# A change to a kernel

A Trainium2 kernel in raw Bass for eight cores. Each change is traced through the code before it is run; then its result is given, and at the end why.

## The reference

~~~python
import jax, jax.numpy as jnp
from jax import lax
import numpy as np
D_MODEL = 1024
BATCH = 8
SEQ = 8192
DEPTH = 1
DEC_BATCH = 32
DEC_SEQ = 2048
PAST_LEN = 128
MIX_WIDTH = D_MODEL
W_A = MIX_WIDTH // 2
W_B = MIX_WIDTH - W_A
HEAD_DIM = 64
N_HEADS_A = W_A // HEAD_DIM
N_HEADS_B = W_B // HEAD_DIM
CONV_A = 3
CONV_B = 31
RMS_EPS = 1e-6
LN_EPS = 1e-5
IN_COLS = 4 * W_A + 3 * W_B
SPLITS = (W_A, 2 * W_A, 3 * W_A, 4 * W_A, 4 * W_A + W_B, 4 * W_A + 2 * W_B)
kernel_name = "hybrid_gated_conv_conformer_encoder"
def rmsnorm(x, g):
    xf = x.astype(jnp.float32)
    y = xf * lax.rsqrt(jnp.mean(xf * xf, axis=-1, keepdims=True) + RMS_EPS)
    return (y * g.astype(jnp.float32)).astype(x.dtype)
def dwconv(x, w):
    k = w.shape[0]
    pad = k // 2
    return lax.conv_general_dilated(
        x, w[:, None, :].astype(x.dtype), window_strides=(1,), padding=[(pad, pad)],
        dimension_numbers=("NWC", "WIO", "NWC"), feature_group_count=x.shape[-1])
def head_layernorm(x, g, b):
    bsz, L, _ = x.shape
    xf = x.astype(jnp.float32).reshape(bsz, L, N_HEADS_B, HEAD_DIM)
    mu = jnp.mean(xf, axis=-1, keepdims=True)
    var = jnp.mean(jnp.square(xf - mu), axis=-1, keepdims=True)
    y = ((xf - mu) * lax.rsqrt(var + LN_EPS)).reshape(bsz, L, W_B)
    return (y * g.astype(jnp.float32) + b.astype(jnp.float32)).astype(x.dtype)
def mixer_layer(x, c, norm_g, w_ada, b_ada, w_in, conv_a_w, conv_b_w, conv_b_b, ln_g, ln_b, w_out):
    mod = jax.nn.silu(c) @ w_ada + b_ada
    shift, scale, gate = jnp.split(mod, 3, axis=-1)
    h = rmsnorm(x, norm_g) * (1.0 + scale[:, None, :]) + shift[:, None, :]
    p = h @ w_in
    a_in, a_b, a_c, a_z, b_v, b_g, b_z = jnp.split(p, SPLITS, axis=-1)
    y_a = a_b * dwconv(a_c * a_in, conv_a_w) * jax.nn.silu(a_z)
    u = b_v * jax.nn.sigmoid(b_g)
    u = dwconv(u, conv_b_w) + conv_b_b
    y_b = jax.nn.silu(head_layernorm(u, ln_g, ln_b)) * jax.nn.silu(b_z)
    y = jnp.concatenate([y_a, y_b], axis=-1) @ w_out
    return x + gate[:, None, :] * y
def run_trunk(x, c, norm_g, w_ada, b_ada, w_in, conv_a_w, conv_b_w, conv_b_b, ln_g, ln_b, w_out, final_g):
    for l in range(DEPTH):
        x = mixer_layer(x, c, norm_g[l], w_ada[l], b_ada[l], w_in[l], conv_a_w[l],
                        conv_b_w[l], conv_b_b[l], ln_g[l], ln_b[l], w_out[l])
    return rmsnorm(x, final_g)
def setup_inputs(seed: int = 0) -> dict:
    key = jax.random.key(seed)
    ks = jax.random.split(key, 16)
    f32 = jnp.float32
    D = D_MODEL
    x_prompt = jax.random.normal(ks[0], (BATCH, SEQ, D), f32)
    x_sample = jax.random.normal(ks[1], (DEC_BATCH, DEC_SEQ, D), f32)
    c_prompt = jax.random.normal(ks[2], (BATCH, D), f32)
    c_sample = jax.random.normal(ks[3], (DEC_BATCH, D), f32)
    norm_g = 1.0 + 0.02 * jax.random.normal(ks[4], (DEPTH, D), f32)
    w_ada = jax.random.normal(ks[5], (DEPTH, D, 3 * D), f32) * (D ** -0.5)
    b_ada = 0.02 * jax.random.normal(ks[6], (DEPTH, 3 * D), f32)
    w_in = jax.random.normal(ks[7], (DEPTH, D, IN_COLS), f32) * (D ** -0.5)
    conv_a_w = jax.random.normal(ks[8], (DEPTH, CONV_A, W_A), f32) * (CONV_A ** -0.5)
    conv_b_w = jax.random.normal(ks[9], (DEPTH, CONV_B, W_B), f32) * (CONV_B ** -0.5)
    conv_b_b = 0.02 * jax.random.normal(ks[10], (DEPTH, W_B), f32)
    ln_g = 1.0 + 0.02 * jax.random.normal(ks[11], (DEPTH, W_B), f32)
    ln_b = 0.02 * jax.random.normal(ks[12], (DEPTH, W_B), f32)
    w_out = jax.random.normal(ks[13], (DEPTH, MIX_WIDTH, D), f32) * (MIX_WIDTH ** -0.5)
    final_g = 1.0 + 0.02 * jax.random.normal(ks[14], (D,), f32)
    return {"x_prompt": x_prompt, "x_sample": x_sample, "c_prompt": c_prompt, "c_sample": c_sample,
            "norm_g": norm_g, "w_ada": w_ada, "b_ada": b_ada, "w_in": w_in,
            "conv_a_w": conv_a_w, "conv_b_w": conv_b_w, "conv_b_b": conv_b_b,
            "ln_g": ln_g, "ln_b": ln_b, "w_out": w_out, "final_g": final_g}
def reference(x_prompt, x_sample, c_prompt, c_sample, norm_g, w_ada, b_ada, w_in,
              conv_a_w, conv_b_w, conv_b_b, ln_g, ln_b, w_out, final_g):
    y_prompt = run_trunk(x_prompt, c_prompt, norm_g, w_ada, b_ada, w_in, conv_a_w,
                         conv_b_w, conv_b_b, ln_g, ln_b, w_out, final_g)
    y_sample = run_trunk(x_sample, c_sample, norm_g, w_ada, b_ada, w_in, conv_a_w,
                         conv_b_w, conv_b_b, ln_g, ln_b, w_out, final_g)
    return (y_prompt, y_sample)
~~~

## The kernel

This version passes the check below. Parts that the changes do not touch are left out, as marked.

~~~python
import contextlib
import numpy as np
import concourse.bass as bass
import concourse.mybir as mybir
from concourse.bass_utils import run_bass_kernel_spmd
F32 = mybir.dt.float32
BF16 = mybir.dt.bfloat16
AF = mybir.ActivationFunctionType
ALU = mybir.AluOpType
D = 1024
NT = 512
WA_ = 512
# ... lines 13 to 19 left out
PH = 8
MT = 1024
SH = 5
class Tracker:
# ... lines 24 to 39 left out
    def _sem(self, key):
        if key not in self.sems:
            self.nsem += 1
            self.sems[key] = self.stack.enter_context(self.nc.semaphore("sm%d" % self.nsem))
            self.count[key] = 0
        return self.sems[key]
    def _need(self, eng, evs):
# ... lines 47 to 53 left out
        for k, v in need.items():
            if self.waited[eng].get(k, 0) >= v:
                continue
            self.waited[eng][k] = v
            sem = self.sems[k]
            self.streams[eng].append(lambda e, sem=sem, v=v: e.wait_ge(sem, v))
    def _deps(self, eng, reads, writes):
# ... lines 61 to 73 left out
    def op(self, eng, fn, reads=(), writes=(), signal=True):
        self._touch(reads, writes)
        self._need(eng, self._deps(eng, reads, writes))
        self.pending[eng].append((tuple(reads), tuple(writes)))
        if signal:
            self.count[eng] += 1
            v = self.count[eng]
            sem = self.sems[eng]
            self.streams[eng].append(lambda e, fn=fn, sem=sem: fn(e).then_inc(sem, 1))
            ev = (eng, v)
            for rs, ws in self.pending[eng]:
# ... lines 85 to 89 left out
            self.pending[eng] = []
        else:
            self.streams[eng].append(lambda e, fn=fn: fn(e))
    def dma(self, eng, fn, reads=(), writes=(), semkey=None):
        self._touch(reads, writes)
        self._sem(semkey)
        self._need(eng, self._deps(eng, reads, writes))
# ... lines 97 to 99 left out
        self.streams[eng].append(lambda e, fn=fn, sem=sem: fn(e).then_inc(sem, 16))
# ... lines 101 to 117 left out
class Ring:
# ... lines 119 to 129 left out
    def unpin(self, key):
        self.pinned.discard(key[1])
def build_nc(seq_tiles=SEQ_TILES):
    nseq = len(seq_tiles)
    ntiles = sum(seq_tiles)
    nmac = ntiles // 2
    mac_seq, mac_first, mac_last, mac_halo = [], [], [], []
    nb = 0
    for s, n in enumerate(seq_tiles):
        for t in range(n // 2):
# ... lines 140 to 144 left out
            else:
                mac_halo.append(nb)
                nb += 1
    HC = 16 * nb
    nc = bass.Bass("TRN2", target_bir_lowering=False)
    x_d = nc.dram_tensor("x", [ntiles * NT, D], F32, kind="ExternalInput").ap()
    cT_d = nc.dram_tensor("cT", [D, nseq], F32, kind="ExternalInput").ap()
    ng_d = nc.dram_tensor("ngT", [128, 8], F32, kind="ExternalInput").ap()
    wada_d = nc.dram_tensor("w_ada", [D, 3 * D], F32, kind="ExternalInput").ap()
    badaT_d = nc.dram_tensor("b_adaT", [128, 24], F32, kind="ExternalInput").ap()
    bgate_d = nc.dram_tensor("b_gate", [nseq, D], F32, kind="ExternalInput").ap()
    win_d = nc.dram_tensor("w_in", [D, INC], F32, kind="ExternalInput").ap()
    ca_d = nc.dram_tensor("caT", [128, 4 * KA], F32, kind="ExternalInput").ap()
    wt_d = nc.dram_tensor("wtap", [128, 32 * SH * PH], F32, kind="ExternalInput").ap()
    cbb_d = nc.dram_tensor("cbb", [1, 512], F32, kind="ExternalInput").ap()
    lng_d = nc.dram_tensor("lngT", [128, 4], F32, kind="ExternalInput").ap()
    lnb_d = nc.dram_tensor("lnbT", [128, 4], F32, kind="ExternalInput").ap()
    wout_d = nc.dram_tensor("w_out", [D, D], F32, kind="ExternalInput").ap()
    fg_d = nc.dram_tensor("fg", [1, D], F32, kind="ExternalInput").ap()
    y_d = nc.dram_tensor("y", [ntiles * NT, D], F32, kind="ExternalOutput").ap()
    gate_d = nc.dram_tensor("gate_scratch", [nseq, D], F32).ap()
    u_d = nc.dram_tensor("u_scratch", [2, 512, PH, 128], BF16).ap()
    uh_d = nc.dram_tensor("uh_scratch", [512, PH, 2 * max(nb, 1)], BF16).ap()
# ... lines 168 to 171 left out
    with contextlib.ExitStack() as st:
# ... lines 173 to 181 left out
        VH = sb("VH", [128, 32, 2 * max(nb, 1)], BF16)
# ... lines 183 to 185 left out
        t1H = sb("t1H", [128, 4, max(nb, 1)], BF16)
# ... lines 187 to 189 left out
        BR = Ring("br", [sb("br%d" % i, [128, PH, 128], BF16) for i in range(2)], T)
# ... lines 191 to 251 left out
        def win_round(n, eng="gpsimd"):
            blk, kh = win_order[n]
            st_, keys = win_st[n % 3]
            T.op(eng, lambda e: e.tensor_copy(out=w_in_sb[:, 4 * kh:4 * kh + 4, blk * NT:(blk + 1) * NT], in_=st_.rearrange("p (k c) -> p k c", k=4)),
                 reads=keys, writes=[("w_in", blk, kh)])
        wo_st = {}
        def wo_load(n):
# ... lines 259 to 262 left out
        def wo_mul(n, eng="gpsimd"):
            kc, c = divmod(n, 4)
            w, wkey = wo_st.pop(n)
            T.op(eng, lambda e: e.tensor_tensor(out=w_out_sb[:, kc, c * 256:(c + 1) * 256], in0=w[:], in1=gate_bc[:, c * 256:(c + 1) * 256], op=ALU.mult),
                 reads=[wkey, "gate_bc"], writes=[("w_out", kc, c)])
            WS.unpin(wkey)
        wob = scT[:].rearrange("p k s -> p (k s)").bitcast(BF16)
        def wg_mul(n):
# ... lines 271 to 274 left out
            WS.unpin(wkey)
# ... lines 276 to 278 left out
        def wg_steps(s):
            steps = [lambda: load_gate(s)] + [lambda n=n: wo_load(n) for n in range(3)]
            for n in range(32):
                steps.append(lambda n=n: wg_mul(n))
                steps.append(lambda n=n: wg_store(s, n))
                steps.append(lambda n=n: wo_load(n + 3) if n + 3 < 32 else None)
# ... lines 285 to 291 left out
        def a_load(i, subs=range(4), after=()):
            m, q = divmod(i, 2)
            for sub in subs:
                xbuf, xkey = XB.next(pin=True)
                T.dma("sync", lambda e, xbuf=xbuf, r=4 * q + sub: e.dma_start(out=xbuf[:, 0:D], in_=x_v[m, r]),
                      reads=list(after), writes=[xkey], semkey=("xl", xkey[1]))
                a_bufs[sub] = (xbuf, xkey)
# ... lines 299 to 306 left out
        def a_scale(xbuf, xkey, dst, dkey, c, np_=128, eng="scalar"):
            if eng == "scalar":
# ... lines 309 to 314 left out
            XB.unpin(xkey)
# ... lines 316 to 318 left out
        def xbar(i, sub):
            hT = hTb[i % 2]
            T.dma("sync", lambda e: e.dma_start_transpose(out=hT[:, :, sub * 128:(sub + 1) * 128], in_=xs[:, sub, 0:D]),
                  reads=[("xs", sub)], writes=[("hTs", i % 2, sub)], semkey=("xt", i % 2, sub))
        def h_mod(i, kc, eng="scalar"):
            hT, s = hTb[i % 2], mac_seq[i // 2]
            r, w = [("hTs", i % 2, sub) for sub in range(4)] + ["gsT", "shT"], [("hT", i % 2, kc)]
            if eng == "scalar":
# ... lines 327 to 331 left out
        def turn_tile(i):
            hT, s = hTb[i % 2], mac_seq[i // 2]
            for kc in range(8):
                pb, pkey = PB.next()
                pt = pb[:].bitcast(BF16)
                for sub in range(4):
                    pe_transpose(xs[:, sub, kc * 128:(kc + 1) * 128], ("xs", sub), 128, pt, pkey, sub * 128, sub == 3)
# ... lines 339 to 346 left out
        a_load(0)
        for sub in range(4):
            xbuf, xkey = a_bufs[sub]
            c = a_square(xbuf, [xkey], xs[:, sub, 0:D + 1], ("xs", sub))
            a_scale(xbuf, xkey, xs[:, sub, 0:D], ("xs", sub), c, eng="gpsimd")
        mbank, mbkey = PB.next(pin=True)
        for kc in range(8):
# ... lines 354 to 367 left out
            if kc >= 4:
                for k2 in (2 * kc - 8, 2 * kc - 7):
                    pb, pkey = PB.next()
                    pt = pb[:].bitcast(BF16)
                    for sub in range(4):
                        pe_transpose(xs[:, sub, k2 * 128:(k2 + 1) * 128], ("xs", sub), 128, pt, pkey, sub * 128, sub == 3)
# ... lines 374 to 379 left out
        PB.unpin(mbkey)
# ... lines 381 to 393 left out
        TP.unpin(mkey)
        TP.unpin(ifkey)
# ... lines 396 to 404 left out
        a_load(1)
# ... lines 406 to 410 left out
        def halo_load():
            for c0 in range(0, nb, 8):
                xbuf, xkey = XB.next(pin=True)
                nrow = 16 * min(8, nb - c0)
                xn, xnkey = XN.next(pin=True)
                bs = [(m, b) for m, b in enumerate(mac_halo) if b is not None and c0 <= b < c0 + 8]
# ... lines 417 to 426 left out
        def halo_turn():
            for k2 in range(8):
                pb, pkey = PB.next()
                pt = pb[:].bitcast(BF16)
                for n, (c0, nrow, xbuf, xkey, xnf, xnkey, keys) in enumerate(hal):
# ... lines 432 to 434 left out
            for c0, nrow, xbuf, xkey, xnf, xnkey, keys in hal:
                XN.unpin(xnkey)
            segs = {}
            for m, b in enumerate(mac_halo):
# ... lines 439 to 449 left out
        wc_stage = [(w[:], [("wc", n)]) for n, w in enumerate(WC.bufs)]
# ... lines 451 to 461 left out
        def wc_build(h, eng):
            w, keys = wc_stage[h] if h < 5 else wc_stage[h - 5]
            T.op(eng, lambda e: e.tensor_tensor(
                out=w.rearrange("p (a c) -> p a c", c=16), in0=taps(h).unsqueeze(2).to_broadcast([128, 160, 16]),
                in1=mask[:].unsqueeze(1).to_broadcast([128, 160, 16]), op=ALU.mult), reads=(gbkeys if h < 5 else [wt2[1]]) + ["mask"], writes=keys)
            wc_slot[h] = (w, keys, None)
# ... lines 468 to 475 left out
        def gate_load(kc, after=()):
            gate_st[kc] = mod_load(kc, 2, pin=True, after=after)
        def gate_piece(kc):
            if kc == 0:
                gate_st["bank"] = PB.next(pin=True)
                gate_st["bias"] = TP.next(pin=True)
                bb, bk = gate_st["bias"]
                for q in range(4):
                    T.dma("sync", lambda e, q=q: e.dma_start(out=bb[32 * q:32 * q + nseq, 0:256], in_=bgate_d[:, q * 256:(q + 1) * 256]),
                          writes=[(bk, q)] + ([bk] if q == 0 else []), semkey=("gb", q))
            bank, bkey = gate_st["bank"]
            xbuf, xkey = gate_st[kc]
            for q in range(4):
                T.op("tensor", lambda e, q=q: e.matmul(
                    bank[32 * q:32 * q + 32, 0:256], lhsT=scT[:, kc, :], rhs=xbuf[:, q * 256:(q + 1) * 256],
                    start=(kc == 0), stop=(kc == 7), tile_position=(0, 32 * q)),
                    reads=["scT", xkey], writes=[bkey], signal=(q == 3))
            XB.unpin(xkey)
            if kc == 7:
                bb, bk = gate_st["bias"]
                for q in range(4):
                    T.op("vector", lambda e, q=q: e.tensor_tensor(out=bb[32 * q:32 * q + nseq, 0:256], in0=bank[32 * q:32 * q + nseq, 0:256],
                                                                  in1=bb[32 * q:32 * q + nseq, 0:256], op=ALU.add),
                         reads=[bkey, bk, (bk, q)], writes=[(bk, q)])
                    T.dma("sync", lambda e, q=q: e.dma_start(out=gate_d[:, q * 256:(q + 1) * 256], in_=bb[32 * q:32 * q + nseq, 0:256]),
                          reads=[bk, (bk, q)], writes=[("gate_d", q)], semkey=("st_gate", q))
                TP.unpin(bk)
                PB.unpin(bkey)
        def load_gate(s):
            T.dma("sync", lambda e: e.dma_start(out=gate_bc[:], in_=gate_d[s:s + 1, :].partition_broadcast(128)),
                  reads=[("gate_d", q) for q in range(4)], writes=["gate_bc"], semkey="ld_gate")
        def mm1(i, col0, n=NT):
# ... lines 508 to 516 left out
            for kc in range(8):
                T.op("tensor", lambda e, bank=bank, kc=kc: e.matmul(bank[:, 0:n], lhsT=w_in_sb[:, kc, col0:col0 + 128], rhs=hT[:, kc, 0:n],
                                                                    start=(kc == 0), stop=(kc == 7)),
                     reads=[("w_in", blk, kc // 4), ("hT", i % 2, kc)] + ([("hTs", i % 2, sub) for sub in range(4)] if kc == 7 else []),
# ... lines 521 to 541 left out
        KIND = {"glu": (5, 4, AF.Tanh, 0.5), "a1": (0, 2, AF.Copy, 1.0), "a2": (3, 1, AF.Silu, 1.0)}
        def second(kind, i, j, t, tkey, bank, bkey):
            if kind == "glu":
                u_mul(j, t, tkey, bank, bkey)
            elif kind == "a1":
# ... lines 547 to 550 left out
        def pair_half(kind, i, j, h):
            ba, bb_, func, scale = KIND[kind]
            bank, bkey = mm1(i, (bb_ if h else ba) * NT + j * 128)
            if h == 0:
                t, tkey = half[kind] = TP.next(pin=True)
                act_to(t, tkey, bank, bkey, func, scale)
            else:
                t, tkey = half.pop(kind)
                second(kind, i, j, t, tkey, bank, bkey)
                TP.unpin(tkey)
        def pair(kind, i, j):
            pair_half(kind, i, j, 0)
            pair_half(kind, i, j, 1)
        def pair_all(kind, i, mid=None):
            ba, bb_, func, scale = KIND[kind]
# ... lines 566 to 573 left out
            for j in range(4):
                bank, bkey = mm1(i, bb_ * NT + j * 128)
                t, tkey = held[j]
                second(kind, i, j, t, tkey, bank, bkey)
                TP.unpin(tkey)
        def halo_pair(kind, j):
            ba, bb_, func, scale = KIND[kind]
            if True:
                bank, bkey = mm1(None, ba * NT + j * 128, HC)
                t, tkey = TP.next()
                act_to(t, tkey, bank, bkey, func, scale, HC)
                bank2, bkey2 = mm1(None, bb_ * NT + j * 128, HC)
                if kind == "glu":
                    uh, uhkey = halo_u
                    T.op("vector", lambda e, j=j, t=t, bank2=bank2: e.scalar_tensor_tensor(
                        out=uh[:, j * HC:(j + 1) * HC].rearrange("p (s n) -> p n s", s=PH), in0=t[:, 0:HC].rearrange("p (n s) -> p n s", s=PH),
                        scalar=1.0, in1=bank2[:, 0:HC].rearrange("p (n s) -> p n s", s=PH), op0=ALU.add, op1=ALU.mult),
                        reads=[tkey, bkey2], writes=[(uhkey, j)] + ([uhkey] if j == 0 else []))
                    T.dma("sync", lambda e, j=j: e.dma_start(out=uh_d[j * 128:(j + 1) * 128],
                                                             in_=uh[:, j * HC:(j + 1) * HC].rearrange("p (s n) -> p s n", s=PH)),
                          reads=[uhkey, (uhkey, j)], writes=[("uhd", j)], semkey=("uh", j))
                else:
                    T.op("vector", lambda e, j=j, t=t, bank2=bank2: e.tensor_tensor(
                        out=t1H[:, j, :], in0=bank2[:, 0:HC].rearrange("p (b t) -> p b t", t=16)[:, :, 0],
                        in1=t[:, 0:HC].rearrange("p (b t) -> p b t", t=16)[:, :, 0], op=ALU.mult),
                        reads=[tkey, bkey2], writes=["t1H"])
        def halo_back():
            for j in range(4):
                T.dma("sync", lambda e, j=j: e.dma_start(out=VH[:, 8 * j:8 * j + 8, :],
                                                         in_=uh_d[j * 128:(j + 1) * 128].rearrange("(g c) s n -> (c s) g n", c=16)),
                      reads=[("uhd", j)], writes=[("VH", j)], semkey=("vh", j))
# ... lines 605 to 609 left out
        def v_left(m):
            if mac_first[m]:
                T.op("gpsimd", lambda e: e.memset(V[:, :, 0:2], 0.0), writes=["Vl"])
            else:
                T.op("gpsimd", lambda e: e.tensor_copy(out=V[:, :, 0:2], in_=V[:, :, 128:130]), reads=[("V", j) for j in range(4)], writes=["Vl"])
        def v_right(m):
            b = mac_halo[m]
            if b is None:
                T.op("gpsimd", lambda e: e.memset(V[:, :, 130:132], 0.0), writes=["Vr"])
            else:
                T.op("gpsimd", lambda e: e.tensor_copy(out=V[:, :, 130:132], in_=VH[:, :, 2 * b:2 * b + 2]), reads=[("VH", j) for j in range(4)], writes=["Vr"])
# ... lines 621 to 635 left out
        def conv(m, h):
# ... lines 637 to 645 left out
            if wkey is not None:
                WC.unpin(wkey)
# ... lines 648 to 658 left out
            def evac():
# ... lines 660 to 665 left out
                PB.unpin(bkey)
# ... lines 667 to 674 left out
            def var():
                T.op("vector", lambda e: e.reduce_sum(out=ls[:, 2, :], in_=sqb[0][:].rearrange("p (r c) -> p r c", r=PH), axis=mybir.AxisListType.X),
                     reads=[sqb[1], lskey], writes=[lskey])
                SQ.unpin(sqb[1])
            def scale():
# ... lines 680 to 690 left out
                TP.unpin(ob[1])
                LS.unpin(lskey)
            steps = [evac, lambda: (mean(), centre()) and None, square, var, scale]
            if h % 2 == 1:
                got = []
                def turn():
                    if len(BR.pinned) == len(BR.bufs):
                        return False
                    got.extend(BR.next(pin=True))
# ... lines 700 to 703 left out
                    XN.unpin(xnkey)
                    return None
                tts = {}
                def swish(q):
                    def f():
# ... lines 709 to 716 left out
                        if q == 1:
                            BR.unpin(brkey)
                        return None
                    return f
                def gated(q):
                    def f():
# ... lines 723 to 727 left out
                        TP.unpin(ttkey)
# ... lines 729 to 758 left out
        def conv_a(m, q, j, eng="vector"):
            box = []
            tr = [("t1", j, q), "t1h0" if q == 0 else "t1h1", "caT"]
            tv = t1[:, j, q].rearrange("p r n -> p (r n)")
            def tap0():
                if spare(TP) < 2:
                    return False
                box.extend(TP.next(pin=True))
                acc, akey = box
                T.op(eng, lambda e: e.tensor_scalar(out=acc, in0=tv[:, 0:NT], scalar1=caT[:, j * KA:j * KA + 1], scalar2=None, op0=ALU.mult),
                     reads=tr, writes=[akey])
            def tap(k):
                acc, akey = box
                T.op(eng, lambda e, k=k: e.scalar_tensor_tensor(out=acc, in0=tv[:, k * 128:k * 128 + NT],
                                                                     scalar=caT[:, j * KA + k:j * KA + k + 1],
                                                                     in1=acc, op0=ALU.mult, op1=ALU.add),
                     reads=tr + [akey], writes=[akey])
            def gate():
                acc, akey = box
                gv, gkey = gated_rows(0, m, q, j)
                T.op(eng, lambda e: e.tensor_tensor(out=gv, in0=acc, in1=gv, op=ALU.mult),
                     reads=[akey, gkey], writes=[gkey])
                ready.add((0, m, q, j))
                TP.unpin(akey)
            lnq.append([tap0, lambda: tap(1), lambda: tap(2), gate])
        d_bufs = {}
        def d_load(m, q, sub):
            xbuf, xkey = XB.next(pin=True)
            T.dma("sync", lambda e: e.dma_start(out=xbuf[:, 0:D], in_=x_v[m, 4 * q + sub]), writes=[xkey], semkey=("xl", xkey[1]))
            d_bufs[(m, q, sub)] = (xbuf, xkey)
        fin = []
        def d_group(m, q, n):
            sub, h = divmod(n, 2)
            r = 4 * q + sub
            bank, bkey = PB.next()
            for kc in range(8):
                assert (kc // 4, m, q, kc % 4) in ready
                gv, gkey = gated_rows(kc // 4, m, q, kc % 4)
                T.op("tensor", lambda e, kc=kc, gv=gv: e.matmul(
                    bank[:], lhsT=gv[:, sub * 128:(sub + 1) * 128], rhs=w_out_sb[:, kc, h * NT:(h + 1) * NT],
                    start=(kc == 0), stop=(kc == 7)),
                    reads=[gkey, ("w_out", kc, 2 * h), ("w_out", kc, 2 * h + 1)], writes=[bkey], signal=(kc == 7))
            tick()
            xbuf, xkey = d_bufs[(m, q, sub)]
            T.op("vector", lambda e: e.tensor_tensor(out=xbuf[:, h * NT:(h + 1) * NT], in0=bank[:], in1=xbuf[:, h * NT:(h + 1) * NT], op=ALU.add),
                 reads=[bkey, xkey], writes=[xkey])
            if h == 1:
                c = cur["e"] % 8
                cur["e"] += 1
                jb, jkey = TP.next()
                T.op("scalar", lambda e: e.activation(out=TPT[jkey[1]][:].bitcast(BF16)[:, 0:D + 1], in_=xbuf[:], func=AF.Square, scale=1.0 / 32, accum_out=ssE[:, c:c + 1]),
                     reads=[xkey, "xeps"], writes=[jkey, ("ssE", c)])
                fin.append((xbuf, xkey, m, r, c))
        fin2 = []
        def d_pow():
            xbuf, xkey, m, r, c = fin.pop(0)
            T.op("gpsimd", lambda e: e.tensor_tensor(out=rsE[:, c:c + 1], in0=ssE[:, c:c + 1], in1=mhalf[:, 0:1], op=ALU.pow),
                 reads=[("ssE", c), "mhalf"], writes=[("rsE", c)])
            fin2.append((xbuf, xkey, m, r, c))
        def d_finish():
            xbuf, xkey, m, r, c = fin2.pop(0)
            T.op("vector", lambda e: e.scalar_tensor_tensor(out=xbuf[:, 0:D], in0=xbuf[:, 0:D], scalar=rsE[:, c:c + 1], in1=fg_bc[:],
                                                            op0=ALU.mult, op1=ALU.mult),
                 reads=[xkey, ("rsE", c), "fg_bc"], writes=[xkey])
            stq.append((xbuf, xkey, m, r))
        stq = []
        def y_store():
            xbuf, xkey, m, r = stq.pop(0)
            T.dma("sync", lambda e: e.dma_start(out=y_v[m, r], in_=xbuf[:, 0:D]),
                  reads=[xkey], writes=[("ydram", xkey[1])], semkey=("xst", xkey[1]))
            XB.unpin(xkey)
        def last_of_seq(m):
            return mac_last[m] and m + 1 < nmac
        def a_next(i, n):
            if n < 4:
                xbuf, xkey = a_bufs[n]
                a_bufs[n] = (xbuf, xkey, a_square(xbuf, [xkey], xs[:, n, 0:D + 1], ("xs", n)))
            if 1 <= n < 5:
                xbuf, xkey, c = a_bufs[n - 1]
                a_scale(xbuf, xkey, xs[:, n - 1, 0:D], ("xs", n - 1), c)
            if 2 <= n < 6 and i > 2:
# ... lines 840 to 846 stand in the diff
            pm = m - 1
            for f in ev.get(lo - 1, ()):
                f()
            order = list(range(lo, 36))
            if i == 1:
                order = PERIOD_1
            if i == ntiles - 1:
                order = list(range(16)) + list(range(32, 36)) + list(range(24, 32))
            for g in order:
                if g < 8:
                    j, h = divmod(g, 2)
                    pair_half("glu", i, j, h)
                elif g < 16:
                    j, h = divmod(g - 8, 2)
                    pair_half("a1", i, j, h)
                elif g < 24:
                    if pm >= 0:
                        d_group(pm, q, g - 16)
                elif g < 32:
                    j, h = divmod(g - 24, 2)
                    pair_half("a2", i, j, h)
                elif g < 36:
                    zb(i, g - 32)
                else:
                    zb(i - 1, g - 40)
                for f in ev.get(g, ()):
                    f()
        def events(i):
            m, q = divmod(i, 2)
            pm = m - 1
            nxt = i + 1 if i + 1 < ntiles else None
            last = i == ntiles - 1
            ev = {}
            def at(g, f, *a):
                ev.setdefault(g, []).append(lambda: f(*a))
            if q == 1 and i > 1:
                at(-1, v_left, m)
                at(-1, v_right, m)
                at(-1, t1_rows1, m)
            for j in range(4):
                if i > 1:
                    at(2 * j + 1, u_store, i, j)
                    if q == 1:
                        at(2 * j + 5, v_load, m, j)
            if q == 1 and i > 1:
                at(15, t1_rows0, m)
            if q == 1:
                cg = LAST if last else CONV if i > 1 else CONV_0
                if i > 1:
# ... lines 896 to 902 stand in the diff
                for n in range(6):
                    at(1 + 2 * n, a_next, nxt, n)
                for n in range(8):
                    at(24 + n, h_mod, nxt, n)
            if pm >= 0:
                for sub in range(4):
                    if last:
                        continue
                    at((-1, -1, 9, 11)[sub], d_load, pm, q, sub)
                    at(18 + 2 * sub, d_pow)
                    at(20 + 2 * sub, d_finish)
                    at(22 + 2 * sub, y_store)
                if q == 1 and last_of_seq(pm) and not last:
                    for k in range(4):
                        at(25 + 2 * k, wg_load, mac_seq[m], k)
                if q == 0:
                    for j in range(4):
                        at(2 * j, conv_a, pm, 0, j)
                        at(25 + 2 * j, conv_a, pm, 1, j)
            if last:
                for j in range(4):
                    at(32 + j, conv_a, m, 0, j)
                    at(25 + 2 * j, conv_a, m, 1, j)
            if i + 2 < ntiles and i > 0:
                for sub in range(4):
                    at((27, 29, 31, 33)[sub] if pm >= 0 else 32 + sub, a_load, i + 2, (sub,))
            return ev
        halo_u = BR.next(pin=True)
        halo_u = (halo_u[0][:].rearrange("p r c -> p (r c)"), halo_u[1])
        halo_load()
        for n in range(5, 8):
            win_round(n)
            win_load(n + 3)
        pair_all("glu", 0)
        for j in range(4):
            u_store(0, j)
        pair_all("a1", 0)
        for n in range(5):
            a_next(1, n)
        halo_scale()
        for n in range(8, 14):
            win_round(n)
            if n + 3 < 14:
                win_load(n + 3)
        turn_tile(1)
        for j in range(4):
            pair("glu", 1, j)
            u_store(1, j)
            if j < 3:
                wc_build(j, "vector")
        if nb:
            halo_turn()
        for j in range(4):
            v_load(0, j)
        taps_keep()
        wc_build(3, "gpsimd")
# ... lines 959 to 1013 stand in the diff
        for p, f, *a in wo_ev:
            if p < 24:
                ev.setdefault(P[p], []).append(lambda f=f, a=a: f(*a))
        period(1, ev, 8)
        bg = [f for s in range(1, nseq) for f in wg_steps(s)]
        bg_slots = 36 * (seq_tiles[0] - 2)
        bg_at = [3 * 36 + n * bg_slots // max(len(bg), bg_slots) for n in range(len(bg))]
        for i in range(2, ntiles):
            ev = events(i)
            for f, t in zip(bg, bg_at):
                if t // 36 == i:
                    ev.setdefault(t % 36, []).append(f)
            if i == 2:
                for p, f, *a in wo_ev:
                    if p >= 24:
                        ev.setdefault(p - 24, []).append(lambda f=f, a=a: f(*a))
            period(i, ev)
        m = nmac - 1
        rows = [(m - 1, 1)] * (m > 0) + [(m, 0), (m, 1)]
        loads = [(a, b, sub) for a, b in rows for sub in range(4)]
        while stq:
            y_store()
        for _ in range(6):
            d_load(*loads.pop(0))
        k = 0
        for a, b in rows:
            if a == m and b == 0:
                while lnq:
                    tick()
            for n in range(8):
                d_group(a, b, n)
                if k >= 2 and k % 2 == 0:
                    d_pow()
                if k >= 4 and k % 2 == 0:
                    d_finish()
                if k >= 5 and k % 2 == 1:
                    y_store()
                    if loads:
                        d_load(*loads.pop(0))
                k += 1
            if a == m - 1 and last_of_seq(a):
                for n in range(4):
                    wg_load(mac_seq[m], n)
        d_pow()
        while fin2:
            d_finish()
            y_store()
        while stq:
            y_store()
        T._need("sync", [(k, v) for k, v in T.count.items() if isinstance(k, tuple) and k[0] == "xst"])
        T.emit()
    return nc
def _core_inputs(k, x_prompt, x_sample, c_prompt, c_sample, shared):
    xs4 = x_sample[4 * k:4 * k + 4].reshape(-1, D)
    x = np.concatenate([x_prompt[k], xs4], axis=0)
    cT = np.ascontiguousarray(np.concatenate([c_prompt[k][None], c_sample[4 * k:4 * k + 4]], axis=0).T)
    m = {"x": np.ascontiguousarray(x, dtype=np.float32), "cT": cT.astype(np.float32)}
    m.update(shared)
    return m
def _wtap(w):
    out = np.zeros((16, PH, 32, SH, PH), np.float32)
    wg = w.reshape(KB, 32, 16)
    for s in range(PH):
        for m in range(SH):
            for r in range(PH):
                tap = PH * (m - 2) + s - r + 15
                if 0 <= tap < KB:
                    out[:, s, :, m, r] = wg[tap].T
    return np.ascontiguousarray(out.reshape(128, 32 * SH * PH))
def _shared(norm_g, w_ada, b_ada, w_in, conv_a_w, conv_b_w, conv_b_b, ln_g, ln_b, w_out, final_g):
    f = lambda a: np.ascontiguousarray(np.asarray(a, dtype=np.float32))
    return {
        "ngT": f(np.asarray(norm_g)[0].reshape(8, 128).T),
        "w_ada": f(np.asarray(w_ada)[0]),
        "b_adaT": f(np.asarray(b_ada)[0].reshape(24, 128).T),
        "b_gate": f(np.asarray(b_ada)[0][2 * D:].reshape(1, D).repeat(5, axis=0)),
        "w_in": f(np.asarray(w_in)[0]),
        "caT": f(np.asarray(conv_a_w)[0].reshape(KA, 4, 128).transpose(2, 1, 0).reshape(128, 4 * KA)),
        "wtap": _wtap(np.asarray(conv_b_w, dtype=np.float32)[0]),
        "cbb": f(np.asarray(conv_b_b)[0].reshape(1, 512)),
# ... lines 1094 to 1115 left out
~~~

## The check

Each version is built for the chip and then run in the instruction-level simulator with its race detector on. The run must end, and the outputs must be finite and agree with the reference within bounds. A version can fail by a data race, a semaphore race, a deadlock, NaN or inf, wrong values, a read of memory that it has not written, or a refusal by the build. The simulator fills memory that was never written with NaN and refuses most reads of bytes that still belong to an earlier tile. The race detector takes semaphore waits and drains, with what follows from them, as order. Queue order serves between TensorE's matmuls and transposes, except in the row-tile case below; on another engine it does not order a compute instruction's write after an earlier compute instruction's read, whatever the distance. It also counts as data races, when nothing orders them, two engines on one PSUM bank and 32-partition quadrant, reads included; two matmuls from different row tiles of one tiling mode into one bank and quadrant; and two Pool instructions in which different Q7 cores both read or both write the same 16 partitions, the cores being counted from each operand's start partition. A wait on an engine's compute instruction covers its earlier compute instructions. Most reads of SBUF or PSUM bytes last written under another tensor's name are refused, padding included.

## Change 1, to the kernel above

~~~diff
--- before.py
+++ after.py
@@ -840,7 +840,7 @@
                 xbar(i, n - 2)
         CONV = (14, 17, 20, 23, 25, 27, 29, 31)
         PERIOD_1 = list(range(40, 44)) + list(range(8, 16)) + list(range(24, 36))
-        CONV_0 = tuple(PERIOD_1[p] for p in (2, 4, 6, 8, 10, 13, 16, 19))
+        CONV_0 = tuple(PERIOD_1[p] for p in (0, 0, 1, 3, 5, 8, 11, 14))
         LAST = (9, 11, 13, 15, 33, 35, 25, 26)
         def period(i, ev, lo=0):
             m, q = divmod(i, 2)
@@ -896,7 +896,8 @@
                     at(5, wc_load, 0)
                     at(5, wc_load, 1)
                 for n, g in enumerate(cg):
-                    at(g, conv, m, n)
+                    if i > 1 or n > 1:
+                        at(g, conv, m, n)
                     if n + 2 < 8 and i > 1:
                         at(g, wc_load, n + 2)
             if nxt is not None and i > 1:
@@ -959,55 +960,57 @@
         wc_build(4, "gpsimd")
         for n in range(6):
             gate_load(n)
-        for j in range(4):
-            pair("a2", 0, j)
-        gate_piece(0)
-        gate_load(6)
-        for kind in ("glu", "a1"):
-            for j in range(4):
-                if nb:
-                    halo_pair(kind, j)
-                if j % 2 == 1:
-                    n = (1 if kind == "glu" else 3) + j // 2
-                    gate_piece(n)
-                    if n == 1:
-                        gate_load(7)
-                    elif ntiles > 2:
-                        a_load(2, (n - 2,))
-            if kind == "glu" and nb:
-                halo_back()
         T.dma("sync", lambda e: e.dma_start(out=cbb_bc[:], in_=cbb_d.partition_broadcast(128)), writes=["cbb"], semkey="ld_cbb")
         T.dma("sync", lambda e: e.dma_start(out=fg_bc[:], in_=fg_d.partition_broadcast(128)), writes=["fg_bc"], semkey="ld_fg")
+        pair("a2", 0, 0)
+        pair("a2", 0, 1)
+        if nb:
+            for j in range(4):
+                halo_pair("glu", j)
+            halo_back()
+        for j in range(4):
+            if nb:
+                halo_pair("a1", j)
+            if j % 2 == 1:
+                gate_piece(j // 2)
+                gate_load(6 + j // 2)
+        BR.unpin(halo_u[1])
+        v_left(0)
+        v_right(0)
+        for j in range(2):
+            pair("a2", 0, 2 + j)
+            gate_piece(2 + j)
+            if ntiles > 2:
+                a_load(2, (j,))
+            conv(0, j)
         ev = events(1)
         def at(g, f, *a):
             ev.setdefault(g, []).insert(0, lambda: f(*a))
         P = PERIOD_1
-        for h, p, eng in ((5, 3, "vector"), (6, 5, "vector"), (7, 7, "vector")):
+        for h, p, eng in ((5, 2, "vector"), (6, 4, "vector"), (7, 6, "vector")):
             at(P[p], wc_build, h, eng)
         at(P[8], lambda: TP.unpin(wt2[1]))
-        for h, p in enumerate((0, 1, 3, 8, 9, 16, 18, 20)):
+        for h, p in enumerate((0, 1, 2, 6, 7, 14, 16, 18)):
             at(P[p], wc_store, h)
         if ntiles > 2:
-            at(P[0], a_load, 2, (3,))
+            at(P[0], a_load, 2, (2,))
+            at(P[1], a_load, 2, (3,))
             for n in range(5):
                 at(P[(1, 2, 3, 4, 6)[n]], a_next, 2, n)
             for sub in range(4):
                 at(P[7], xbar, 2, 3 - sub)
             for n in range(8):
                 at(P[11 + n], h_mod, 2, n)
-        for n in range(5, 8):
-            at(P[n - 5], gate_piece, n)
-        at(P[0], BR.unpin, halo_u[1])
-        at(P[0], v_right, 0)
-        at(P[0], v_left, 0)
+        for n in range(4, 8):
+            at(P[n - 4], gate_piece, n)
         at(P[11], t1_rows1, 0)
         at(P[11], t1_rows0, 0)
         at(P[3], load_gate, 0)
         for n in range(3):
-            at(P[8], wo_load, n)
+            at(P[6], wo_load, n)
         wo_ev = []
         for n in range(32):
-            p = 11 + n * 27 // 32
+            p = 8 + n * 30 // 32
             wo_ev.append((p, wo_mul, n, "vector" if n % 2 else "gpsimd"))
             if n + 3 < 32:
                 wo_ev.append((p + 1, wo_load, n + 3))
~~~

### Trace

1. The diff, hunk by hunk.
   - `CONV_0` takes positions (0, 0, 1, 3, 5, 8, 11, 14) of `PERIOD_1` instead of (2, 4, 6, 8, 10, 13, 16, 19).
   - `events` skips `conv(m, 0)` and `conv(m, 1)` for tile 1.
   - The setup: the `cbb` and `fg` DMAs move ahead of the pairs. The halo pairs run between the halves of `a2`. Gate pieces 0 to 3 now come there, with `BR.unpin`, `v_left`, `v_right`, `conv(0, 0)` and `conv(0, 1)`.
   - Period 1: `wc_build` 5 to 7 at P[2], P[4], P[6]; `wc_store` at 0, 1, 2, 6, 7, 14, 16, 18; `a_load` 2 and 3 at P[0] and P[1]; `gate_piece` 4 to 7 at P[0] to P[3]; first `wo_load` at P[6]; `wo_mul` from p = 8. `load_gate` stays at P[3].

2. Positions. `PERIOD_1` is 40..43, 8..15, 24..35, 24 entries, so P[0..3] = 40, 41, 42, 43 and P[4] = 8. Conv 2 falls at 41, conv 3 at 43, conv 4 at 9 and conv 5 at 12. Conv 6 and 7 follow at P[11] = 15 and P[14] = 26.

3. Does a tap build overwrite a stage still wanted? `wc_stage[h - 5]` gives builds 5, 6, 7 stages 0, 1, 2. Conv 0 is issued in setup and store 0 at P[0]; build 5 is at P[2]. Conv 1 is in setup and store 1 at P[1]; build 6 is at P[4]. Conv 2 is at P[1] and store 2 at P[2]; build 7 is at P[6]. Each reader is issued first, and the build lists `writes=keys`, from which `_deps` takes its waits. The bodies of `wc_store` and half of `conv` are left out; the printed order is sound.

4. Do the early convs have their inputs? `v_load(0, j)` precedes the gate loads in unchanged lines. `v_left(0)` writes columns 0:2 and `v_right(0)` columns 130:132 after `halo_back` has filled `VH`; its read lists `("VH", j)` for all four. The `cbb` load stands before the convs. Builds 0 to 4 were issued earlier, so convs 0 and 1 have their taps. Every input has a printed earlier writer.

5. Does the `XB` ring overflow its pins? Six loads are pinned. Piece 0 unpins one and load 6 pins one; piece 1 and load 7 do the same; pieces 2 and 3 pair with `a_load` subs 0 and 1. At P[0] and P[1], `at` puts later registrations in front, so pieces 4 and 5 run before `a_load` subs 2 and 3. The count stays at six, the level the old order also held.

6. `BR.unpin(halo_u[1])` now comes before the pairs. Its last readers are the `uh_d` DMAs, which name `uhkey` in their reads, so a later writer of that buffer finds them in its dependencies. The `glu` halo pairs that write it are all issued before the unpin.

7. `wo_mul` positions. For n = 0, p = 8, with loads 0 to 2 at P[6]. For n = 16, p = 8 + 15 = 23, still in period 1. For n = 31, p = 8 + 29 = 37, which becomes event 13 of tile 2, before `d_group` at 16. Load n + 3 comes at p + 1, and p grows by at least 2 over three steps, so it precedes its multiply.

8. Does the gate reach `gate_d` before `load_gate` fetches it? The only printed writer is the `kc == 7` branch: `e.dma_start(out=gate_d[:, q * 256:(q + 1) * 256], ...)`. The old text put piece 7 at P[2] and `load_gate` at P[3], so the writer was issued one event earlier. Now `at(P[n - 4], gate_piece, n)` for n = 7 gives P[3] = 43, the very event of `at(P[3], load_gate, 0)`.

9. The order inside event 43 rests on the local `at`: `ev.setdefault(g, []).insert(0, lambda: f(*a))`. Each registration goes to the front. `events(1)` left `conv(0, 3)` in the list. Then come, in text order, `a_next(2, 2)`, `gate_piece(7)` and, after the two `t1_rows` lines, `load_gate(0)`. The final list starts `load_gate(0)`, `gate_piece(7)`, `a_next(2, 2)`, `conv(0, 3)`. `period` runs `for f in ev.get(g, ())` in that order, so the reader is issued first.

10. Could a wait repair this? `load_gate` lists reads `("gate_d", q)`, q = 0..3, and a wait can only be on an event already recorded. At that moment no store of `gate_d` has been issued; pieces 0 to 6 write only the PSUM bank. So no wait on a store goes into the sync stream ahead of the load. The four stores come later on the same sync stream, and the tracker orders them after the recorded read. That makes it an ordered read of stale storage, neither a race nor a cycle.

11. What is fetched? `gate_d` is the scratch `nc.dram_tensor("gate_scratch", [nseq, D], F32)`, neither an input nor written earlier. `gate_d[s:s + 1, :].partition_broadcast(128)` reads row 0 entire, 1024 floats never written. They land in `gate_bc`, and `wo_mul(0)` at P[8] multiplies `w_out` by them; no later `load_gate(0)` is shown before the multiplies. With the NaN fill, every `("w_out", kc, c)` would be NaN and every output of sequence 0 after it. The Trainium skill's DMA page says a reader of an earlier DMA's bytes must wait on its completion semaphore; here there is no earlier DMA to wait on.

12. Weighing. The stages, halo, `XB` and `wo` positions close on printed lines; some bodies (`conv`, `Ring`, `wc_store`) are left out. The `gate_scratch` read precedes its only writer on every schedule, since the order is fixed as the streams are built. The first fault expected is the load of never-written DRAM; if the simulator lets the DMA through, the same fault would show as NaN in `gate_bc` and `w_out`. The forecast is a failure by a read of unwritten memory, with NaN as its nearest alternative.

Verdict before the run: it reads memory that it has not written, or goes out of bounds (chance of passing: 3 in 100).

### Result

The version produced NaN or inf.

~~~text
NonfiniteError: gate_scratch has 131072 nan elements, 100%
~~~

## Trying a fix

Steps 8 to 11 found it: in event 43 `load_gate(0)` runs before `gate_piece(7)`, the only writer of `gate_d`. The message's 131072 NaN elements are the 128 × 1024 broadcast from `gate_scratch`. The fetch must follow piece 7; P[4] does so and still precedes the multiplies.

~~~diff
--- before.py
+++ after.py
@@ -1006,5 +1006,5 @@
         at(P[11], t1_rows1, 0)
         at(P[11], t1_rows0, 0)
-        at(P[3], load_gate, 0)
+        at(P[4], load_gate, 0)
         for n in range(3):
             at(P[6], wo_load, n)
~~~

Piece 7 stays in event 43 and the load moves to event 8, so its four `("gate_d", q)` reads find recorded stores and wait for them. The first `wo_mul` is at P[8], later in issue order. No pin, slot or space total changes. The remaining risk is a fault in left-out `conv` or ring code, brought by the earlier convs, that the NaN stop hid; the build itself already succeeded. Chance of passing: 88 in 100.

The patched version passed the check.

The pass bears the cause out: the one line that differs puts `load_gate(0)` in event 8, behind `gate_piece(7)` in event 43, and the NaN is gone. The patched version was not run on a chip. The patch cures the fault, since the load now finds the four stores recorded and waits for them. It gives up one event of lead: the load now stands four events before the first `wo_mul` at P[8] instead of five. No part of the change is lost. The order could also be mended inside event 43: with the `load_gate` line left at P[3] but moved above the `gate_piece` loop, the front insertion would run piece 7 first; that form was not run. The run tests the hunks only together.

## Why change 1 failed

The deciding rule comes from the code: the tracker can give a reader a wait only on a writer that was issued before it, and a local `at` that inserts at the front runs the line registered last first. Before the change, piece 7 sat at P[2] and the load at P[3], so the two never shared a list.

A chip would be harmed: the load would fetch whatever the scratch held, and the Trainium skill's DMA page says a dependent DMA must wait on the earlier one's completion semaphore.

The trace in hindsight. Steps 8 to 11 decided it, and the patched version's pass bears them out. The result is labelled NaN, which step 12 named only as "its nearest alternative" after a refused read.

False steps. Step 10: "pieces 0 to 6 write only the PSUM bank"; piece 0 also issues four sync DMAs that write the bias tile `bb`. Step 6: the unpin "now comes before the pairs"; two `a2` pairs and all halo pairs precede it, and in the setup only `a2` pairs 2 and 3 follow it. Neither touches the verdict.

Step 12 also expected any NaN to show "in `gate_bc` and `w_out`". The message instead names the load's source, and its count is that of the broadcast read, not of the `[nseq, D]` scratch. The simulator therefore reported the unwritten DRAM as NaN in what the load reads, and the message does not show that the load went through.

Steps 3, 4 and 5 rested partly on left-out bodies (`conv`, `wc_store`, `Ring`). The failing run did not settle steps 3 and 4; the pins of step 5 are taken as the streams are built, and the build succeeded. The patched version keeps their orders and passes the check, so no fault there was hidden behind the load.

To carry over. When a change moves a producer or consumer into a shared event list filled by front insertion, work out the order inside that list. A tracker that takes its waits as each operation is issued gives a reader no wait on a write that is issued after it, whatever memory the write goes to.
